# A change to a kernel

A Trainium2 kernel in raw Bass. Each change is traced through the code before it is run; then its result is given, and at the end why.

## The inputs

From the reference program:

~~~python
D_MODEL = 1024
BATCH = 1
SEQ = 256
DEPTH = 2
GRID_W = 64
CTX_LEN = 256
HEAD_DIM = 64
ROPE_BASE = 10000.0
NORM_EPS = 1e-6
GN_EPS = 1e-5
NEG_INF = -1e30
NA_HEADS = D_MODEL // HEAD_DIM // 2
NA_ROWS = 8
NA_COLS = 16
RET_HEADS = D_MODEL // HEAD_DIM // 2
RET_CHUNK = 128
W_A = NA_HEADS * HEAD_DIM
W_B = RET_HEADS * HEAD_DIM
AB_SPLITS = (W_A, 2 * W_A, 3 * W_A, 3 * W_A + W_B, 3 * W_A + 2 * W_B, 3 * W_A + 3 * W_B)
AB_IN = 3 * W_A + 4 * W_B
AB_OUT = W_A + W_B
SWA_Q_HEADS = D_MODEL // HEAD_DIM
SWA_KV_HEADS = 4
SWA_WINDOW = 128
SWA_Q_W = SWA_Q_HEADS * HEAD_DIM
SWA_KV_W = SWA_KV_HEADS * HEAD_DIM
SWA_IN = SWA_Q_W + 2 * SWA_KV_W
SWA_OUT = SWA_Q_W
PEER_HEADS = 8
PEER_KEYS = 128
PEER_EXPERTS = PEER_KEYS * PEER_KEYS
PEER_TOPK = 16
PEER_QDIM = 256
PEER_BLOCK = 128
kernel_name = 'hybrid_na_retention_swa_peer'
_drawn_inputs = setup_inputs
def setup_inputs(seed: int = 0) -> dict:
    key = jax.random.key(seed)
    ks = jax.random.split(key, 24)
    f32 = jnp.float32
    n_even = (DEPTH + 1) // 2
    n_odd = DEPTH // 2
    nrm = lambda k, shape, s: jax.random.normal(k, shape, f32) * s
    base_decay = jnp.log(-jnp.log1p(-jnp.power(2.0, -5.0 - jnp.arange(RET_HEADS, dtype=f32))))
    return {
        'x': nrm(ks[0], (BATCH, SEQ, D_MODEL), 1.0),
        'c': nrm(ks[1], (BATCH, D_MODEL), 1.0),
        'ctx': nrm(ks[2], (BATCH, CTX_LEN, D_MODEL), 1.0),
        'c_ctx': nrm(ks[3], (D_MODEL,), 1.0),
        'mod_w': nrm(ks[4], (DEPTH, D_MODEL, 6 * D_MODEL), D_MODEL ** -0.5),
        'mod_b': nrm(ks[5], (DEPTH, 6 * D_MODEL), 0.02),
        'norm1_g': 1.0 + nrm(ks[6], (DEPTH, D_MODEL), 0.02),
        'norm2_g': 1.0 + nrm(ks[7], (DEPTH, D_MODEL), 0.02),
        'ab_w_in': nrm(ks[8], (n_even, D_MODEL, AB_IN), D_MODEL ** -0.5),
        'ab_w_out': nrm(ks[9], (n_even, AB_OUT, D_MODEL), AB_OUT ** -0.5),
        'na_q_norm': 1.0 + nrm(ks[10], (n_even, HEAD_DIM), 0.02),
        'na_k_norm': 1.0 + nrm(ks[11], (n_even, HEAD_DIM), 0.02),
        'na_rpb': nrm(ks[12], (n_even, NA_HEADS, 2 * NA_ROWS - 1, 2 * NA_COLS - 1), 0.1),
        'ret_log_decay': base_decay[None, None, :] + nrm(ks[13], (n_even, 2, RET_HEADS), 0.05),
        'swa_w_in': nrm(ks[14], (n_odd, D_MODEL, SWA_IN), D_MODEL ** -0.5),
        'swa_w_out': nrm(ks[15], (n_odd, SWA_OUT, D_MODEL), SWA_OUT ** -0.5),
        'swa_q_norm': 1.0 + nrm(ks[16], (n_odd, HEAD_DIM), 0.02),
        'swa_k_norm': 1.0 + nrm(ks[17], (n_odd, HEAD_DIM), 0.02),
        'swa_sink': nrm(ks[18], (n_odd, SWA_Q_HEADS), 0.5),
        'peer_w_q': nrm(ks[19], (DEPTH, D_MODEL, PEER_HEADS * PEER_QDIM), D_MODEL ** -0.5),
        'peer_sub_keys': nrm(ks[20], (DEPTH, PEER_HEADS, 2, PEER_KEYS, PEER_QDIM // 2), (PEER_QDIM // 2) ** -0.5),
        'peer_u': nrm(ks[21], (DEPTH, PEER_EXPERTS, D_MODEL), D_MODEL ** -0.5),
        'peer_v': nrm(ks[22], (DEPTH, PEER_EXPERTS, D_MODEL), 0.5),
    }
def setup_inputs(seed=0):
    import zlib
    import numpy as np
    out = dict(_drawn_inputs(seed))
    spreads = {}
    factors = {'na_q_norm': 5.492,
     'na_k_norm': 4.765,
     'na_rpb': 3.386,
     'swa_q_norm': 8.0,
     'swa_k_norm': 8.0,
     'swa_sink': 8.0}
    for name, (base, spread) in spreads.items():
        noise = np.random.default_rng([zlib.crc32(name.encode()), seed]).standard_normal(out[name].shape)
        drawn = base * np.exp(spread * noise) if base else spread * noise
        out[name] = __import__('jax').numpy.asarray(drawn.astype(out[name].dtype))
    for name, factor in factors.items():
        out[name] = (out[name] * factor).astype(out[name].dtype)
    return out
~~~

## The kernel

This version passes the check below. Parts that the changes do not touch are left out, as marked.

~~~python
from contextlib import ExitStack
import numpy as np
import concourse.bass as bass
from concourse import mybir
ALU = mybir.AluOpType
ACT = mybir.ActivationFunctionType
AX = mybir.AxisListType.X
F32 = mybir.dt.float32
U32 = mybir.dt.uint32
P = 128
D = 1024
KC = D // P
TOK = 256
NT = 2 * TOK // P
HD = 64
GRID_W = 64
NA_ROWS, NA_COLS = 8, 16
WINDOW = 128
NEG = -1e30
LOWEST = -3.4e38
HEADS0 = 8
HEADS1, KV1 = 16, 4
BLK = 512
NW = 5
PH = 8
TOPK = 16
NU = 7
NV = 7
NV1 = NV + 3
NR = 4
PAIR = 2 * TOPK
LAG = PAIR + 4
ACT_AFTER, DVE_AFTER = 1, 2
T_ID = 0
T_ROPE = T_ID + P
T_DIST = T_ROPE + 2 * 96
T_IOTA = T_DIST + 2 * TOK
T_PERM = T_IOTA + TOPK
T_SUM4 = T_PERM + P
T_MASK = T_SUM4 + 2
T_END = T_MASK + 7 * P
# ... lines 42 to 60 left out
def bias_places():
    rows = TOK // GRID_W
    kr = min(NA_ROWS, rows)
    t = np.arange(TOK)
    r, c = t // GRID_W, t % GRID_W
    r0 = np.clip(r - kr // 2, 0, rows - kr)
    c0 = np.clip(c - NA_COLS // 2, 0, GRID_W - NA_COLS)
    dr = r[None, :] - r[:, None] + NA_ROWS - 1
    dc = c[None, :] - c[:, None] + NA_COLS - 1
    inside = ((r[None] >= r0[:, None]) & (r[None] < r0[:, None] + kr)
              & (c[None] >= c0[:, None]) & (c[None] < c0[:, None] + NA_COLS))
    return dr, np.where(inside, dc, 2 * NA_COLS - 1)
def spread(costs, first, last):
    total, at, out = sum(costs), 0.0, []
    for c in costs:
        out.append(first + int(at / total * (last - first)))
        at += c
    return out
def backbone(nc, a, out):
    with ExitStack() as ctx:
        def sb(name, shape, dt=F32):
            return ctx.enter_context(nc.sbuf_tensor(name, shape, dt))
        def sem(name):
            return ctx.enter_context(nc.semaphore(name))
        PASS = [(0, [2, 3]), (0, [0, 1]), (1, [0]), (1, [1])]
        NORM = [(0, [2, 3]), (0, [0, 1]), (1, [2, 3]), (1, [0]), (1, [1])]
        KIND0 = ["q", "k", "v", "rq", "rk", "rv", "gate"]
        UNITS, U_OF = [], []
# ... lines 89 to 99 left out
        P_OF = [(U_OF[0][0], U_OF[0][1] - 2)] + U_OF[1:]
        NORMED, TURNED = ("q", "k", "kv"), ("q", "k", "kv", "rq", "rk")
        normed = [sum(u[3] in NORMED for u in UNITS[:n]) for n in range(len(UNITS) + 1)]
        turned = [sum(u[3] in TURNED for u in UNITS[:n]) for n in range(len(UNITS) + 1)]
        ITEMS, I_OF = [], []
# ... lines 105 to 108 left out
        EARLY, LATE = 2, 3
        LAST_I = [I_OF[n][1] for n in (0, 1, LATE, 4)]
        J_OF = [0, 1, 3, 4, 5]
        KEYS1 = [2, 3, 0, 1]
        LATE_S = [(0, 1), (6, 7)]
        XN_OF = np.cumsum([0] + [len(tl) for _, tl in NORM]).tolist()
        T_OF = np.cumsum([0] + [len(tl) for _, tl in PASS]).tolist()
        TILE = [(l, t) for l, tl in PASS for t in tl]
        RET = [0, HEADS0, 3 * HEADS0]
        RMS = {k: n for n, k in enumerate([("n1", 0), ("n2", 0), ("n2", 1), ("n1", 1), ("n2", 2), ("n2", 3), ("n1", 2),
                                           ("n1", 3), ("n1", 4), ("n2", 4), ("n2", 5)])}
        ROW = {k: n for n, k in enumerate([(p, w) for p in range(4) for w in ("g1", "A2", "sh2", "g2")
                                           if (p, w) != (3, "g2")])}
        VEC = {"g1": 2, "sh2": 3, "A2": 4, "g2": 5}
        X = sb("resid", [P, NT, D])
        W = sb("wring", [P, NW, 1024])
        G2 = sb("g2_row", [P, D])
        TB = sb("table", [P, T_MASK])
        VC = sb("vec_cols", [P, P])
        MC = [sb(f"mod_cols{l}", [P, 48, 2]) for l in range(2)]
        SC = sb("silu_c", [P, KC, 32])
        gains = sb("gains", [P, 4, HD])
        LG = sb("log_gamma", [P, 4, 16])
# ... lines 132 to 137 left out
        TOPV = sb("top_vals", [P, 3, 16, TOPK])
        TOPI = sb("top_idx", [P, 3, 16, TOPK], U32)
        IDX = sb("idx", [P, NR, TOPK], U32)
        BEST = sb("best", [P, NR, TOPK])
        EXPS = sb("exps", [P, NR, TOPK])
        EZ = sb("exp_sum", [P, 3, NR])
        ri = sb("route_idx", [P, 3, TOPK], U32)
        rf = sb("route_idx_f", [P, 4, TOPK])
        rc = sb("route_cand", [P, 2, TOPK * TOPK])
        av_ = sb("act_w", [P, 3, 2, TOPK])
        spread_w = sb("spread_w", [P, 2, 1024 + 32])
        w_turned = sb("w_turned", [P, 2, PAIR])
        idx_turned = sb("idx_turned", [P, 3, PAIR], U32)
        UB = sb("u_rows", [P, NU, D])
        VB = sb("v_rows", [P, NV, D])
        H2 = sb("h2", [P, 3, D])
        AR = sb("arena", [P, 18432])
        PS = ctx.enter_context(nc.psum_tensor("ps", [P, 8, 512], F32))
        ident = TB[:, T_ID:T_ID + P]
        perm = TB[:, T_PERM:T_SUM4]
        def view(a0, n, pattern, **k):
            return AR[:, a0:a0 + n].rearrange(pattern, **k)
        QA = view(0, 2048, "p (w c n) -> p w c n", w=2, c=4)
        KA = view(2048, 4096, "p (w c n) -> p w c n", w=2, c=4)
        VA = view(6144, 4096, "p (w t n) -> p w t n", w=2, t=NT)
        SK = view(0, 2048, "p (h n) -> p h n", h=16)
        K1T = view(2048, 2048, "p (c n) -> p c n", c=4)
        V1 = view(4096, 1024, "p (t n) -> p t n", t=NT)
        MASK = AR[:, 5120:5120 + 7 * P]
        Q1T = view(6144, 2048, "p (t c n) -> p t c n", t=2, c=8)
        O = view(10240, 2048, "p (t n) -> p t n", t=2)
        XN = O
        HT = view(12288, 2048, "p (k n) -> p k n", k=KC)
        M0 = 14336
        SQ = view(M0, 1024, "p (b n) -> p b n", b=2)
        QN = view(M0 + 1024, 1024, "p (b n) -> p b n", b=2)
        T1, T2 = AR[:, M0 + 2048:M0 + 2560], AR[:, M0 + 2560:M0 + 3072]
        PB = view(M0, 1024, "p (b n) -> p b n", b=2)
        PT = view(M0 + 1024, 1024, "p (b k n) -> p b k n", b=2, k=4)
        NB = view(M0 + 2048, 2048, "p (b t n) -> p b t n", b=2, t=2)
        ST = view(M0, 2048, "p (b w n) -> p b w n", b=2, w=2)
        DC = view(M0 + 2048, 1024, "p (w n) -> p w n", w=2)
        DT = view(M0 + 3072, 1024, "p (w n) -> p w n", w=2)
        DC0 = UB[:, 0:4, :].rearrange("p b (h n) -> p (b h) n", h=2)
        OC = view(M0, 1024, "p (t n) -> p t n", t=2)
        ROWS0 = {"g1": VB[:, 2, :], "A2": VB[:, 3, :], "sh2": VB[:, 4, :], "g2": G2[:, :]}
        G1 = [ROWS0["g1"], AR[:, M0:M0 + 1024], AR[:, 8192:9216], AR[:, M0:M0 + 1024]]
        YT = view(M0 + 1024, 1024, "p (b n) -> p b n", b=2)
        A2 = [ROWS0["A2"], AR[:, M0 + 2048:M0 + 3072], AR[:, 9216:10240], AR[:, M0 + 2048:M0 + 3072]]
        SH2 = [ROWS0["sh2"]] + [AR[:, M0 + 3072:M0 + 4096]] * 3
        def MR(l, b):
            return VB[:, b % 2, 0:512] if l == 0 else AR[:, M0 + 2048 + 512 * (b % 2):M0 + 2560 + 512 * (b % 2)]
        def MP(l, b):
            return PS[:, 6 if l == 0 and b >= 4 else b % 2, :]
        def MT(l):
            return PS[:, 7 if l == 0 else 5, :]
        QTB = view(M0, 512, "p (b n) -> p b n", b=2)
        rest_s = view(M0 + 512, 2 * P, "p (e n) -> p e n", e=2)
        HELD = range(4, 12)
        held_s = H2[:, 2, :].rearrange("p (m n) -> p m n", n=P)
        HELD_SLOTS = [16 * k + j for k in range(3, 7) for j in (4, 8)]
        ld_tab, ld_c, ld_x, ld_row, ld_g = sem("ld_tab"), sem("ld_c"), sem("ld_x"), sem("ld_row"), sem("ld_g")
        setup_t, setup_sc, sc_zero, dv = sem("setup_t"), sem("setup_sc"), sem("sc_zero"), sem("dve_chain")
        ld_mask = sem("ld_mask")
        lg_e, lg_done = sem("lg_e"), sem("lg_done")
        w_in = [sem(f"w_in{i}") for i in range(NW)]
        mod_mm, mod_row, mod_tr, mc_done = sem("mod_mm"), sem("mod_row"), sem("mod_tr"), sem("mc_done")
        row_mm, row_ev = sem("row_mm"), sem("row_ev")
        n_ms, n_rt, n_rs = sem("n_ms"), sem("n_rt"), sem("n_rs")
        n1_xn, n1_tr, n1_ev = sem("n1_xn"), sem("n1_tr"), sem("n1_ev")
        pr_half, pr_mm, pr_free, pr_sq, pr_ms = sem("pr_half"), sem("pr_mm"), sem("pr_free"), sem("pr_sq"), sem("pr_ms")
        pr_rt, pr_qn, pr_tr, pr_ev, pr_gate, pr_key = sem("pr_rt"), sem("pr_qn"), sem("pr_tr"), sem("pr_ev"), sem("pr_gate"), sem("pr_key")
        at_s, at_max, at_exp, at_tr = sem("at_s"), sem("at_max"), sem("at_exp"), sem("at_tr")
        at_pT, at_pv, at_o = sem("at_pT"), sem("at_pv"), sem("at_o")
        at_d, at_a = sem("at_d"), sem("at_a")
        nb_in = [sem(f"nb_in{i}") for i in range(2)]
# ... lines 214 to 216 left out
        sk_in, n2_h, n2_tr, n2_ev = sem("sk_in"), sem("n2_h"), sem("n2_tr"), sem("n2_ev")
        held = sem("held")
        pq_mm, pq_ev, ps_mm, tp_done = sem("pq_mm"), sem("pq_ev"), sem("ps_mm"), sem("tp_done")
        routed, exps_done = sem("routed"), sem("exps_done")
        u_in = [sem(f"u_in{i}") for i in range(NU)]
# ... lines 222 to 226 left out
        def group(kind, l, n, b, split, freed):
            for half in range(2):
                for part in range(2):
                    blocks.append(((kind, n, b, half, part), kind, l, b, split, half, part, freed[half]))
        for n in range(4):
            group("mod", 0, 0, n, "K", [(mod_mm, 2 * n + 1), (mod_mm, 2 * n + 2)])
        def in_groups(j, units):
            u0, u1 = U_OF[j]
            for g in dict.fromkeys(UNITS[u][1] for u in range(*units)):
                last = max(u for u in range(u0, u1) if UNITS[u][1] == g)
                group("in", UNITS[u0][0], j, g, "K", [(pr_half, last + 1), (pr_mm, last + 1)])
        def out_groups(p):
            nt, o0 = len(PASS[p][1]), 2 * T_OF[p]
            for b in range(2):
                group("out", PASS[p][0], p, b, "K", [(op_half, o0 + nt * (b + 1)), (op_mm, o0 + nt * (b + 1))])
            for b in range(4):
                group("wq", PASS[p][0], p, b, "C", [(pq_mm, 16 * p + 4 * b + 2), (pq_mm, 16 * p + 4 * b + 4)])
# ... lines 244 to 258 left out
        OUT = [[(0, 1), (0, 0), (1, 0), (1, 1)] if len(tl) == 2 else [(0, 0), (1, 0)] for _, tl in PASS]
        ROWS_IN_OUT = [[], ["A2", "sh2"], [], ["A2", "sh2"]]
        def w_wait(eng, key):
            n = place[key]
            eng.wait_ge(w_in[n % NW], 16 * (n // NW + 1))
            return W[:, n % NW, :].rearrange("p (k n) -> p k n", k=4 if key[0] == "wq" else 2)
        def c_norm(j):
            return [2.0] + [0.5 * len(NORM[j][1])] * 4
        def c_proj(j):
            u0, u1 = U_OF[j]
            return [3.3, 3.9] * (u1 - u0) + [0.5] * 2
        def c_attn(n):
            i0, i1 = I_OF[n]
            return [2.9] * (i1 - i0) + [1.0] * 2
        def c_ret(p):
            return [4.0] * (HEADS0 + 1) + [2.0]
        def c_out(p):
            nt = len(PASS[p][1])
            return [1.8] + [0.5, 0.5, 3.3, 4.7] * nt + [3.3, 4.7] * nt
        def c_prep(p):
            nt = len(PASS[p][1])
            return [2.5] + [0.5] * (4 * nt) + [1.95 * nt] * 16 + [0.5]
        def table_of(*parts):
            out = {}
            for costs, first, last in parts:
                for s in spread(costs, first, last):
                    out[s] = out.get(s, 0) + 1
            return out
# ... lines 287 to 290 left out
        WINDOWS = [(0, 4), (4, 6)]
        READY = [1 + 4 * len(tl) + 5 for _, tl in PASS]
        BESIDE = {0: table_of((c_prep(0)[READY[0]:], 1, 34), (c1[:-12], 34, 14 * TOPK + 8),
# ... lines 294 to 297 left out
        def chain(*steps):
            for s in steps:
                yield from s
        def beside(main, other):
            for _ in main:
                next(other, None)
                yield
            for _ in other:
                yield
        def ready(p, steps):
            for _ in range(READY[p]):
                next(steps)
            return steps
        def steps_at(T0, slot, steps):
            for _ in range(BESIDE[T0].get(slot, 0)):
                next(steps)
        SPLIT = 4 * S1
# ... lines 315 to 325 left out
        def v_place(s):
            return V_AT[s]
        def v_buffer(n):
            if n < NV:
                return VB[:, n, :]
            if n >= NV1:
                return UB[:, n - NV1, :]
            return (H2[:, 0, :], X[:, 2, :], X[:, 3, :])[n - NV]
        def unit_col(s):
            i = s % PAIR
            return 8 * (i % 4) + i // 4
        block = ctx.enter_context(nc.Block())
        @block.sync
        def _(sp):
            sp.dma_start(TB[:, :], a["table"][:, 0:T_MASK]).then_inc(ld_tab, 16)
            sm = W[:, 4, :]
            sp.dma_start(sm[0:96, 0:P], a["mod_b"].rearrange("l (j p) -> (l j) p", p=P)).then_inc(ld_row, 16)
# ... lines 343 to 370 left out
        def _(pool):
            def gather(table, index, rows, landed):
                nc.gpsimd.indirect_dma_start(
                    out=rows, out_offset=None, in_=table,
                    in_offset=bass.IndirectOffsetOnAxis(ap=index, axis=0)).then_inc(landed, 16)
            def u_gather(l, slot):
                g, j = divmod(slot, TOPK)
                if j == 0:
                    pool.wait_ge(routed, g + 1)
                if slot >= NU:
                    pool.wait_ge(u_dot, slot - NU + 1)
                if slot == SPLIT:
                    pool.wait_ge(v_used, SPLIT // 2)
                gather(a[f"peer_u{l}"], IDX[:, g % NR, j:j + 1], UB[:, slot % NU, :], u_in[slot % NU])
# ... lines 385 to 410 left out
        def _(pe):
            def turn(dst, src, n=P):
                return nc.tensor.transpose(dst, src, ident[0:n, 0:n])
# ... lines 414 to 429 left out
            def mod_turn(l, b):
                if l == 1 and b == 0:
                    pe.wait_ge(row_ev, ROW[1, "g2"] + 1)
                pe.wait_ge(mod_row, 12 * l + b + 1)
                for jj in range(4):
                    j = 4 * b + jj
                    mm = nc.tensor.matmul(MT(l)[:, 2 * j:2 * j + 2], MR(l, b)[:, jj * P:(jj + 1) * P],
                                          TB[:, T_SUM4:T_MASK], start=True, stop=True)
                mm.then_inc(mod_tr, 1)
# ... lines 439 to 451 left out
            def norm1(j):
# ... lines 453 to 455 left out
                pe.wait_ge(n1_xn, XN_OF[j + 1])
                pe.wait_ge(*[(mc_done, 1), (tp_done, 16), (tp_done, 32), (pr_ev, turned[U_OF[2][1]]),
                             (pr_ev, turned[U_OF[3][1]])][j])
                if j == 4:
# ... lines 460 to 470 left out
            def proj(j):
                u0, u1 = P_OF[j]
                pe.wait_ge(n1_ev, 4 * min(j, 4) + 4)
                if j:
                    done = (0, 1, 2, 2, 2, 3)[j]
                    pe.wait_ge(pq_ev, 16 * done)
                    pe.wait_ge(tp_done, 16 * done)
                    pe.wait_ge(row_ev, ROW[done - 1, "g2"] + 1)
                if j == 4:
# ... lines 480 to 518 left out
            def keep_busy(bank):
                nc.tensor.matmul(PS[:, bank, TOK:2 * TOK], ident, TB[:, T_DIST:T_DIST + TOK], start=True, stop=True)
# ... lines 521 to 594 left out
            def rows2():
                pe.wait_ge(at_o, I_OF[EARLY][1])
                for which in ("g1", "A2", "sh2"):
                    row(2, which)
                    yield
            def row_g2(p):
                row(p, "g2")
                yield
            def gate_piece(k):
                u = P_OF[0][1] + k // 2
                half = k % 2
                if k == 0:
                    pe.wait_ge(mc_done, 2)
                for c in range(4):
                    if c % 2 == 0:
                        w = w_wait(pe, ("in", 0, UNITS[u][1], half, c // 2))
                    mm = nc.tensor.matmul(PS[:, 6 + k // 2, :], HT[:, 4 * half + c, k // 2 * P:(k // 2 + 1) * P], w[:, c % 2, :],
                                          start=half + c == 0, stop=half + c == 4)
                mm.then_inc((pr_half, pr_mm)[half], 1)
# ... lines 614 to 639 left out
            def ret(p):
# ... lines 641 to 643 left out
                for h in range(HEADS0 + 1):
# ... lines 645 to 656 left out
                    if h >= 1:
                        m = h - 1
                        pe.wait_ge(rt_m, RET[p] + per * h)
                        for t in range(2):
                            todo = [(w, e, (2 if (p == 0 or w == 1) else 0) + e) for w in range(per) for e in range(2)]
                            for n, (w, e, kt) in enumerate(todo):
                                mm = nc.tensor.matmul(PS[:, 4 + t, m * HD:(m + 1) * HD],
                                                      ST[:, m % 2, w, e * TOK + t * P:e * TOK + t * P + P],
                                                      VA[:, 1, kt, m * HD:(m + 1) * HD], start=n == 0, stop=n == len(todo) - 1)
                        mm.then_inc(rt_pv, 1)
                    yield
                yield
            def outp(p):
                l, tl = PASS[p]
                nt, t0 = len(tl), T_OF[p]
                pe.wait_ge(at_o, LAST_I[p])
                if p == 1:
# ... lines 674 to 677 left out
                for u, (b, e) in enumerate(OUT[p]):
                    t = tl[e]
                    if u < nt:
                        if l == 0:
                            pe.wait_ge(rt_o, 2 * p + u + 1)
                        for q in range(2):
                            n = 2 * u + q
                            if n >= 2:
                                pe.wait_ge(op_ev, 2 * t0 + n - 1)
                            for c in range(4):
                                mm = turn(PS[:, 2 + q, c * P:(c + 1) * P], O[:, t % 2, (4 * q + c) * P:(4 * q + c + 1) * P])
                            mm.then_inc(op_tr, 1)
                            yield
                        pe.wait_ge(op_ev, 2 * (t0 + u + 1))
                    if u == 0 and p == 0:
                        pe.wait_ge(row_ev, ROW[0, "sh2"] + 1)
                    if u >= 2:
                        pe.wait_ge(op_x, 2 * t0 + u - 1)
                    for half in range(2):
                        for k in range(4):
# ... lines 698 to 707 left out
            def prep(p):
                l, tl = PASS[p]
                nt, t0 = len(tl), T_OF[p]
                yield
                pe.wait_ge(op_x, 2 * (t0 + nt))
                for n in range(4 * nt):
                    t, q = t0 + n // 4, n // 2 % 2
                    pe.wait_ge(n2_h, t + 1)
                    if n >= 2:
                        pe.wait_ge(n2_ev, 4 * t0 + n - 1)
                    if n % 2 == 0:
                        for c in range(4):
# ... lines 720 to 724 left out
                    yield
                pe.wait_ge(n2_ev, 4 * (t0 + nt))
                pe.wait_ge(sk_in, 16 * min(p + 1, 3))
                lo = (tl[0] % 2) * P
                for hp in range(17):
                    if hp < 16:
                        n = 16 * p + hp
                        if hp >= 2:
                            pe.wait_ge(pq_ev, n - 1)
                        for k in range(KC):
                            if k % 4 == 0:
                                w = w_wait(pe, ("wq", p, hp // 4, hp % 4 // 2, k // 4))
                            mm = nc.tensor.matmul(PS[:, hp % 2, 0:nt * P], w[:, k % 4, (hp % 2) * P:(hp % 2 + 1) * P],
                                                  HT[:, k, lo:lo + nt * P], start=k == 0, stop=k == KC - 1)
                        mm.then_inc(pq_mm, 1)
                    if hp >= 1:
                        m = hp - 1
                        pe.wait_ge(pq_ev, 16 * p + m + 1)
                        if m >= 2:
                            pe.wait_ge(tp_done, 16 * p + m - 1)
                        apart = p == 0 and m in HELD
                        if apart and m - 2 in HELD:
                            pe.wait_ge(held, m - 2 - HELD[0] + 1)
                        for e in range(nt):
                            mm = nc.tensor.matmul(PS[:, (4 if apart and e else 2) + m % 2, e * P:(e + 1) * P], QTB[:, m % 2, e * P:(e + 1) * P],
                                                  SK[:, m, :], start=True, stop=True)
                        mm.then_inc(ps_mm, 1)
                    yield
            def gathers(T0, T1_, steps):
                for slot in range(S1 * T0, S1 * T1_ + LAG):
                    steps_at(T0, slot, steps)
                    s = slot - LAG
                    if s < S1 * T0 or s % 2 == 0:
                        continue
                    if s % S1 == 1 and s > 1:
                        pe.wait_ge(tile_added, s // S1)
                    if s % PAIR == 1:
                        pe.wait_ge(sw_ready, s // PAIR + 1)
# ... lines 763 to 788 left out
        def _(act):
            def load_bias(h):
                act.dma_start(NB[:, h % 2, :, 0:TOK], a["nab"][h].rearrange("(t p) n -> p t n", p=P)).then_inc(nb_in[h % 2], 16)
            def root(which, n, tl):
                act.wait_ge(n_ms, RMS[which, n] + 1)
                lo, hi = tl[0], tl[-1] + 1
                nc.scalar.activation(st[:, 2, lo:hi], st[:, 1, lo:hi], ACT.Sqrt).then_inc(n_rt, 1)
            def ada(l, bs):
                for b in bs:
                    yield
                    act.wait_ge(mod_mm, 24 * l + 2 * b + 2)
                    if b >= 2:
                        act.wait_ge(mod_tr, 12 * l + b - 1)
                    nc.scalar.activation(MR(l, b), MP(l, b), ACT.Copy).then_inc(mod_row, 1)
                    yield
                yield
            def norm1(j):
                l, tl = NORM[j]
                root("n1", j, tl)
                if j == 1:
                    act.wait_ge(ld_x, 16)
                act.wait_ge(n_rs, RMS["n1", j] + 1)
                for t in tl:
                    nc.scalar.activation(XN[:, t % 2, :], X[:, t, :], ACT.Copy, scale=st[:, 3, t:t + 1]).then_inc(n1_xn, 1)
                yield
                for m in range(4):
                    yield
            def proj(j):
# ... lines 817 to 819 left out
                if j == 5:
                    act.wait_ge(ps_mm, 48)
                for u in range(u0, u1 + 2):
                    if u < u1 and j != 4:
# ... lines 824 to 901 left out
            def rows2():
                for _ in range(3):
                    yield
            def row_g2(p):
                yield
            def ret0():
                for e in range(2):
                    act.wait_ge(pr_mm, P_OF[0][1] + e + 1)
                    nc.scalar.activation(O[:, e, 512:1024], PS[:, 6 + e, :], ACT.Silu).then_inc(pr_free, 1)
                row0("g1")
                for k, t in enumerate((1, 0)):
                    act.wait_ge(rt_var, k + 1)
                    nc.scalar.activation(gst[:, 2, t, :], gst[:, 1, t, :], ACT.Sqrt).then_inc(rt_sd, 1)
                    if k == 0:
                        row0("A2")
                        row0("sh2")
                yield
            def row0(which):
                n = ROW[0, which]
                bank = (0, 6)[n % 2]
                act.wait_ge(row_mm, n + 1)
                nc.scalar.activation(ROWS0[which], PS[:, bank:bank + 2, :].rearrange("p b n -> p (b n)"), ACT.Copy).then_inc(row_ev, 1)
            def ret(p):
                dist = TB[:, T_DIST:T_DIST + 2 * TOK]
                act.wait_ge(lg_done, 1)
                for h in range(HEADS0 + 1):
# ... lines 928 to 945 left out
            def outp(p):
                l, tl = PASS[p]
                nt, t0 = len(tl), T_OF[p]
                yield
                for u, (b, e) in enumerate(OUT[p]):
                    t = tl[e]
                    for n in range(2 * u, 2 * u + 2) if u < nt else ():
                        q = n % 2
                        act.wait_ge(op_tr, 2 * t0 + n + 1)
                        if n == 0 and p < 3:
                            act.dma_start(SK, a["subk"][l]).then_inc(sk_in, 16)
                        nc.scalar.activation(HT[:, 4 * q:4 * q + 4, (t % 2) * P:(t % 2 + 1) * P],
                                             PS[:, 2 + q, :].rearrange("p (c n) -> p c n", c=4), ACT.Copy).then_inc(op_ev, 1)
                        if p == 0 and n == 1:
                            row0("g2")
                        yield
                    yield
                    if u == 3:
                        root("n2", t0, tl[0:1])
                    yield
            def prep(p):
                l, tl = PASS[p]
                nt, t0 = len(tl), T_OF[p]
                root("n2", t0 + nt - 1, tl[-1:])
                yield
                for n in range(4 * nt):
                    e, q = n // 4, n // 2 % 2
                    t = tl[e]
                    act.wait_ge(n2_tr, 4 * t0 + n + 1)
                    if n % 2 == 0:
                        nc.scalar.activation(HT[:, 4 * q:4 * q + 4, (t % 2) * P:(t % 2 + 1) * P],
                                             PS[:, 2 + n % 2, :].rearrange("p (c n) -> p c n", c=4), ACT.Copy).then_inc(n2_ev, 1)
                    else:
                        nc.scalar.activation(H2[:, (t0 + e) % 3, q * 512:(q + 1) * 512], PS[:, 2 + n % 2, :], ACT.Copy)\
                          .then_inc(n2_ev, 1)
                    yield
                for hp in range(17):
                    if hp < 16:
                        act.wait_ge(pq_mm, 16 * p + hp + 1)
                        if hp >= 2:
                            act.wait_ge(ps_mm, 16 * p + hp - 1)
                        nc.scalar.activation(QTB[:, hp % 2, 0:nt * P], PS[:, hp % 2, 0:nt * P], ACT.Copy).then_inc(pq_ev, 1)
                    if p == 0 and hp - 1 in HELD:
                        m = hp - 1
                        act.wait_ge(ps_mm, m + 1)
                        nc.scalar.activation(held_s[:, m - HELD[0], :], PS[:, 4 + m % 2, P:2 * P], ACT.Copy).then_inc(held, 1)
                    yield
            def exps(g):
                act.wait_ge(routed, g + 1)
                if g >= NR:
                    act.wait_ge(w_ready, (g - NR) // 2 + 1)
                nc.scalar.activation(EXPS[:, g % NR, :], BEST[:, g % NR, :], ACT.Exp, bias=EZ[:, 0, g % NR:g % NR + 1],
                                     accum_out=EZ[:, 1, g % NR:g % NR + 1]).then_inc(exps_done, 1)
            def spread_out(b):
                act.wait_ge(w_ready, b + 1)
                if b == 0:
                    act.wait_ge(sw_zero, 1)
                if b >= 2:
                    act.wait_ge(v_used, (b - 1) * PAIR // 2)
                for k in range(4):
                    into = spread_w[32 * k:32 * k + 32, b % 2, 8 * k:8 * k + 1024].rearrange("p (q x) -> p q x", q=4)[:, :, 0:232:33]
                    ins = nc.scalar.activation(into, w_turned[32 * k:32 * k + 32, b % 2, :].rearrange("p (q r) -> p q r", q=4), ACT.Copy)
                ins.then_inc(sw_ready, 1)
            def gathers(T0, T1_, steps):
# ... lines 1010 to 1046 left out
        def _(v):
            count = [0]
            def link(ins):
                count[0] += 1
                ins.then_inc(dv, 1)
                v.wait_ge(dv, count[0])
            def rms(which, n, tl, junk):
                for t in tl:
                    ins = nc.vector.tensor_tensor_reduce(junk(t), X[:, t, :], X[:, t, :], 1.0, 0.0, ALU.mult, ALU.add,
                                                         st[:, 0, t:t + 1])
                link(ins)
                lo, hi = tl[0], tl[-1] + 1
                nc.vector.tensor_scalar(st[:, 1, lo:hi], st[:, 0, lo:hi], 1.0 / D, 1e-6, ALU.mult, ALU.add).then_inc(n_ms, 1)
                v.wait_ge(n_rt, RMS[which, n] + 1)
                nc.vector.reciprocal(st[:, 3, lo:hi], st[:, 2, lo:hi]).then_inc(n_rs, 1)
                v.wait_ge(n_rs, RMS[which, n] + 1)
            def row(dst, p, which):
                n = ROW[p, which]
                v.wait_ge(row_mm, n + 1)
                nc.vector.tensor_copy(dst, PS[:, 4:6, :].rearrange("p b n -> p (b n)")).then_inc(row_ev, 1)
            def mod_cols(l, b0, b1):
                v.wait_ge(mod_tr, 12 * l + b1)
                j0, j1 = 4 * b0, 4 * b1
                link(nc.vector.tensor_tensor(MC[l][:, j0:j1, :], MT(l)[:, 2 * j0:2 * j1].rearrange("p (j c) -> p j c", c=2),
                                             VC[:, 48 * l + j0:48 * l + j1].unsqueeze(2).broadcast_to([P, j1 - j0, 2]), ALU.add))
                for at, gn in ((8, 96 + 8 * l), (32, 112 + 8 * l)):
                    if not j0 <= at < j1:
                        continue
                    ins = nc.vector.scalar_tensor_tensor(
                        out=MC[l][:, at:at + 8, :], in0=MC[l][:, at:at + 8, :], scalar=1.0,
                        in1=VC[:, gn:gn + 8].unsqueeze(2).broadcast_to([P, 8, 2]), op0=ALU.add, op1=ALU.mult)
                ins.then_inc(mc_done, 1)
            def ada(l, bs):
                for _ in range(2 * len(bs)):
                    yield
                mod_cols(l, bs[0], bs[-1] + 1)
                yield
# ... lines 1084 to 1102 left out
            def decay_arg(p, h):
                dist = TB[:, T_DIST:T_DIST + 2 * TOK]
                n = HEADS0 * p + h
                arg = DC0[:, h, :] if p == 0 else DT[:, 0, :]
                if p == 1:
                    v.wait_ge(rt_exp, n)
                elif h >= 1:
                    v.wait_ge(rt_arg, h)
                nc.vector.tensor_scalar(arg, dist, 0.0, LG[:, 0, h:h + 1], ALU.max, ALU.mult)
                link(nc.vector.tensor_scalar(DT[:, 1, :], dist, 0.0, LG[:, 1, 8 + h:9 + h], ALU.min, ALU.mult))
                nc.vector.tensor_tensor(arg, arg, DT[:, 1, :], ALU.add).then_inc(rt_arg, 1)
            def part_a(u):
                n = normed[u]
                nh = 4 if UNITS[u][3] == "kv" else 8
                v.wait_ge(pr_sq, n + 1)
                if nh < 8:
                    nc.vector.memset(nst[:, n % 2, 2, nh:8], 1.0)
                link(nc.vector.tensor_reduce(nst[:, n % 2, 2, 0:nh], SQ[:, n % 2, 0:nh * HD].rearrange("p (h d) -> p h d", d=HD),
                                             AX, ALU.add))
                nc.vector.tensor_scalar(nst[:, n % 2, 0, :], nst[:, n % 2, 2, :], 1.0 / HD, 1e-6, ALU.mult, ALU.add)\
                  .then_inc(pr_ms, 1)
            def free_psum(u, ins):
                ins.then_inc(pr_free, 1)
                v.wait_ge(pr_free, u + 1)
            def heads(x):
                return x.rearrange("p (h d) -> p h d", d=HD)
            def rotated(src, nh, t):
                r0 = T_ROPE + 96 * t
                cos = TB[:, r0:r0 + 32].unsqueeze(1).unsqueeze(1).broadcast_to([P, nh, 2, 32])
                nsin = TB[:, r0 + 32:r0 + 64].unsqueeze(1).broadcast_to([P, nh, 32])
                sin = TB[:, r0 + 64:r0 + 96].unsqueeze(1).broadcast_to([P, nh, 32])
                s4 = src.rearrange("p (h e d) -> p h e d", e=2, d=32)
                t1 = T1[:, 0:nh * HD].rearrange("p (h e d) -> p h e d", e=2, d=32)
                t2 = T2[:, 0:nh * HD].rearrange("p (h e d) -> p h e d", e=2, d=32)
                nc.vector.tensor_tensor(t1, s4, cos, ALU.mult)
                nc.vector.tensor_tensor(t2[:, :, 0, :], s4[:, :, 1, :], nsin, ALU.mult)
                return nc.vector.tensor_tensor(t2[:, :, 1, :], s4[:, :, 0, :], sin, ALU.mult)
# ... lines 1140 to 1303 left out
            def rows2():
                row(G1[2], 2, "g1")
                yield
                row(A2[2], 2, "A2")
                yield
                row(SH2[2], 2, "sh2")
                yield
            def row_g2(p):
                v.wait_ge(tile_added, 2 * p)
                row(G2[:, :], p, "g2")
                yield
# ... lines 1315 to 1355 left out
                def centred(t):
                    link(nc.vector.tensor_reduce(gst[:, 0, t, :], heads(PS[:, 4 + t, :]), AX, ALU.add))
                    link(nc.vector.tensor_scalar(gst[:, 0, t, :], gst[:, 0, t, :], 1.0 / HD, None, ALU.mult))
                    link(nc.vector.tensor_tensor(heads(OC[:, t, :]), heads(PS[:, 4 + t, :]),
                                                 gst[:, 0, t, :].unsqueeze(2).broadcast_to([P, 8, HD]), ALU.subtract))
                def variance(t):
                    link(nc.vector.tensor_tensor(DT[:, 0, :], OC[:, t, :], OC[:, t, :], ALU.mult))
                    link(nc.vector.tensor_reduce(gst[:, 3, t, :], heads(DT[:, 0, :]), AX, ALU.add))
                    nc.vector.tensor_scalar(gst[:, 1, t, :], gst[:, 3, t, :], 1.0 / HD, 1e-5, ALU.mult, ALU.add).then_inc(rt_var, 1)
                def gated(t, k):
                    oc = heads(OC[:, t, :])
                    v.wait_ge(rt_sd, 2 * p + k + 1)
                    link(nc.vector.reciprocal(gst[:, 3, t, :], gst[:, 2, t, :]))
                    link(nc.vector.tensor_tensor(oc, oc, gst[:, 3, t, :].unsqueeze(2).broadcast_to([P, 8, HD]), ALU.mult))
                    nc.vector.tensor_tensor(O[:, t, 512:1024], OC[:, t, :], O[:, t, 512:1024], ALU.mult).then_inc(rt_o, 1)
# ... lines 1371 to 1377 left out
            def outp(p):
                l, tl = PASS[p]
                nt, t0 = len(tl), T_OF[p]
                v.wait_ge(at_tr, LAST_I[p])
                if p in (1, 3):
# ... lines 1383 to 1385 left out
                for u, (b, e) in enumerate(OUT[p]):
# ... lines 1387 to 1390 left out
                    if u == 3:
                        norm2(p, 0)
                    v.wait_ge(op_mm, 2 * t0 + u + 1)
                    xs = X[:, t, b * BLK:(b + 1) * BLK]
                    link(nc.vector.tensor_tensor(YT[:, u % 2, :], PS[:, u % 2, :], G1[p][:, b * BLK:(b + 1) * BLK], ALU.mult))
                    nc.vector.tensor_tensor(xs, xs, YT[:, u % 2, :], ALU.add).then_inc(op_x, 1)
                    v.wait_ge(op_x, 2 * t0 + u + 1)
                    for which in ROWS_IN_OUT[p][u:u + 1]:
                        row({"A2": A2[p], "sh2": SH2[p]}[which], p, which)
                    yield
            def norm2(p, e):
                T, t = T_OF[p] + e, PASS[p][1][e]
                h2 = H2[:, T % 3, :]
                v.wait_ge(row_ev, ROW[p, "g2" if p == 0 else "sh2"] + 1)
                if T >= 3:
                    v.wait_ge(u_dot, S1 * (T - 2))
                rms("n2", T, [t], lambda t: h2)
                link(nc.vector.scalar_tensor_tensor(out=h2, in0=X[:, t, :], scalar=st[:, 3, t:t + 1],
                                                    in1=A2[p], op0=ALU.mult, op1=ALU.mult))
                nc.vector.tensor_tensor(h2, h2, SH2[p], ALU.add).then_inc(n2_h, 1)
                v.wait_ge(n2_h, T + 1)
            def prep(p):
                l, tl = PASS[p]
                nt, t0 = len(tl), T_OF[p]
                norm2(p, nt - 1)
                yield
                for n in range(4 * nt):
                    yield
                for hp in range(17):
                    if hp >= 1:
                        m = hp - 1
                        v.wait_ge(ps_mm, 16 * p + m + 1)
                        todo = [(PS[:, 2 + m % 2, e * P:(e + 1) * P], TOPV[:, (t0 + e) % 3, m, :], TOPI[:, (t0 + e) % 3, m, :],
                                 rest_s[:, e, :]) for e in range(1 if p == 0 and m in HELD else nt)]
                        for s, tv, ti, sp_ in todo:
                            ins = nc.vector.max(tv[:, 0:8], s)
                        link(ins)
                        for s, tv, ti, sp_ in todo:
                            nc.vector.max_index(ti[:, 0:8], tv[:, 0:8], s)
                            ins = nc.vector.match_replace(sp_, tv[:, 0:8], s, LOWEST)
                        link(ins)
                        for s, tv, ti, sp_ in todo:
                            ins = nc.vector.max(tv[:, 8:16], sp_)
                        link(ins)
                        for s, tv, ti, sp_ in todo:
                            ins = nc.vector.max_index(ti[:, 8:16], tv[:, 8:16], sp_)
                        ins.then_inc(tp_done, 1)
                        v.wait_ge(tp_done, 16 * p + m + 1)
                    yield
            def held_top(m):
                s, tv, ti, sp_ = held_s[:, m - HELD[0], :], TOPV[:, 1, m, :], TOPI[:, 1, m, :], rc[:, 0, 0:P]
                v.wait_ge(held, m - HELD[0] + 1)
                link(nc.vector.max(tv[:, 0:8], s))
                nc.vector.max_index(ti[:, 0:8], tv[:, 0:8], s)
                link(nc.vector.match_replace(sp_, tv[:, 0:8], s, LOWEST))
                link(nc.vector.max(tv[:, 8:16], sp_))
                link(nc.vector.max_index(ti[:, 8:16], tv[:, 8:16], sp_))
            def route_in_parts(g):
                T, h = divmod(g, 8)
                vals, idx = TOPV[:, T % 3, 2 * h:2 * h + 2, :], TOPI[:, T % 3, 2 * h:2 * h + 2, :]
                best = BEST[:, g % NR, :]
                if g >= 1:
                    v.wait_ge(routed, g)
                if g >= NR:
                    v.wait_ge(exps_done, g - NR + 1)
                nc.vector.tensor_copy(rf[:, 0:2, :], idx)
                cand = rc[:, 0, :].rearrange("p (i j) -> p i j", j=TOPK)
                link(nc.vector.tensor_tensor(cand, vals[:, 0, :].unsqueeze(2).broadcast_to([P, TOPK, TOPK]),
                                             vals[:, 1, :].unsqueeze(1).broadcast_to([P, TOPK, TOPK]), ALU.add))
                link(nc.vector.max(best[:, 0:8], rc[:, 0, :]))
                yield
                nc.vector.tensor_scalar(EZ[:, 0, g % NR:g % NR + 1], best[:, 0:1], -1.0, None, ALU.mult)
                nc.vector.max_index(ri[:, 0, 0:8], best[:, 0:8], rc[:, 0, :])
                link(nc.vector.match_replace(rc[:, 1, :], best[:, 0:8], rc[:, 0, :], LOWEST))
                link(nc.vector.max(best[:, 8:16], rc[:, 1, :]))
                yield
                link(nc.vector.max_index(ri[:, 0, 8:16], best[:, 8:16], rc[:, 1, :]))
                nc.vector.tensor_single_scalar(ri[:, 1, :], ri[:, 0, :], 4, ALU.logical_shift_right)
                link(nc.vector.tensor_single_scalar(ri[:, 2, :], ri[:, 0, :], TOPK - 1, ALU.bitwise_and))
                link(nc.vector.tensor_copy(rf[:, 2:4, :], ri[:, 1:3, :]))
                yield
                for p in range(2):
                    oh = rc[:, p, :].rearrange("p (s k) -> p s k", k=TOPK)
                    ins = nc.vector.tensor_tensor(oh, rf[:, 2 + p, :].unsqueeze(2).broadcast_to([P, TOPK, TOPK]),
                                                  TB[:, T_IOTA:T_PERM].unsqueeze(1).broadcast_to([P, TOPK, TOPK]), ALU.is_equal)
                link(ins)
                for p in range(2):
                    oh = rc[:, p, :].rearrange("p (s k) -> p s k", k=TOPK)
                    ins = nc.vector.tensor_tensor(oh, oh, rf[:, p, :].unsqueeze(1).broadcast_to([P, TOPK, TOPK]), ALU.mult)
                link(ins)
                yield
                link(nc.vector.tensor_reduce(rf[:, 2:4, :], rc[:, :, :].rearrange("p b (s k) -> p b s k", k=TOPK), AX, ALU.add))
                nc.vector.scalar_tensor_tensor(out=IDX[:, g % NR, :], in0=rf[:, 2, :], scalar=float(P), in1=rf[:, 3, :],
                                               op0=ALU.mult, op1=ALU.add).then_inc(routed, 1)
# ... lines 1485 to 1492 left out
            def route(g):
                for _ in route_in_parts(g):
                    pass
# ... lines 1496 to 1522 left out
            def ready_and_route(p):
                steps = prep(p)
                for _ in range(READY[p] - 2):
                    next(steps)
                route(8 * T_OF[p])
                return steps
            def gathers(T0, T1_, steps):
                for slot in range(S1 * T0, S1 * T1_ + LAG):
                    steps_at(T0, slot - DVE_AFTER, steps)
                    if slot % TOPK == 1 and S1 * T0 + TOPK < slot <= S1 * T1_ + 1:
                        weigh(slot // TOPK - 1)
                    if slot % S1 == LAG and slot - S1 >= S1 * T0 and slot < S1 * T1_:
                        add_tile(slot // S1 - 1)
                    if slot >= S1 * T1_:
                        continue
                    g, j = divmod(slot, TOPK)
                    if slot % S1 == 0:
                        v.wait_ge(n2_ev, 4 * (slot // S1 + 1))
                    v.wait_ge(u_in[slot % NU], 16 * (slot // NU + 1))
                    if j == 0 and g >= 2:
                        v.wait_ge(act_done, g - 1)
                    nc.vector.tensor_tensor_reduce(UB[:, slot % NU, :], UB[:, slot % NU, :], H2[:, g // 8 % 3, :], 1.0, 0.0,
                                                   ALU.mult, ALU.add, av_[:, 0, g % 2, j:j + 1]).then_inc(u_dot, 1)
                    if slot in HELD_SLOTS:
                        held_top(HELD[HELD_SLOTS.index(slot)])
                    if slot - S1 * T0 < 2:
                        next(steps)
                    if slot == S1 * T0 + 2:
                        parts = route_in_parts(8 * T0 + 1)
                    if S1 * T0 + 2 <= slot < S1 * T0 + 7:
                        next(parts)
                    if g + 2 < 8 * T1_:
                        if j == TOPK - 5:
                            parts = route_in_parts(g + 2)
                        if j >= TOPK - 5:
                            next(parts)
                assert next(steps, "end") == "end"
                add_tile(T1_ - 1)
            v.wait_ge(setup_t, 1)
            link(nc.vector.tensor_copy(VC[:, :], PS[:, 6, 0:P]))
# ... lines 1563 to 1581 left out
_INS = ["x", "c", "ctx", "c_ctx", "mod_w", "mod_b", "norm1_g", "norm2_g", "ab_w_in", "ab_w_out", "na_q_norm",
        "na_k_norm", "ret_log_decay", "swa_w_in", "swa_w_out", "swa_q_norm", "swa_k_norm", "swa_sink",
        "peer_w_q"]
def kernel(**inputs):
# ... lines 1586 to 1600 left out
    for name, arr in laid.items():
        arr = np.ascontiguousarray(arr)
        arrays[f"in_{name}"] = arr
        aps[name] = nc.dram_tensor(f"in_{name}", arr.shape, mybir.dt.from_np(arr.dtype), kind="ExternalInput").ap()
    out = nc.dram_tensor("out_0", (1, TOK, D), F32, kind="ExternalOutput").ap()
# ... lines 1606 to 1609 left out
~~~

## The check

Each version is built for the chip and then run in the instruction-level simulator with its race detector on. The run must end, and the outputs must be finite and agree with the reference within bounds. A version can fail by a data race, a semaphore race, a deadlock, NaN or inf, wrong values, a read of memory that it has not written, or a refusal by the build. The simulator fills memory that was never written with NaN and refuses most reads of bytes that still belong to an earlier tile.

## Change 1, to the kernel above

~~~diff
--- before.py
+++ after.py
@@ -195,6 +195,10 @@
         rest_s = view(M0 + 512, 2 * P, "p (e n) -> p e n", e=2)
         HELD = range(4, 12)
         held_s = H2[:, 2, :].rearrange("p (m n) -> p m n", n=P)
+        HELD0 = range(8, 16)
+        held0_s = AR[:, M0 + 3072:M0 + 4096].rearrange("p (m n) -> p m n", n=P)
+        HELD0_SLOTS = [37, 40, 50, 54, 66, 70, 82, 86]
+        HELD_COUNT = [sum((m in HELD) + (m in HELD0) for m in range(n + 1)) for n in range(16)]
         HELD_SLOTS = [16 * k + j for k in range(3, 7) for j in (4, 8)]
         ld_tab, ld_c, ld_x, ld_row, ld_g = sem("ld_tab"), sem("ld_c"), sem("ld_x"), sem("ld_row"), sem("ld_g")
         setup_t, setup_sc, sc_zero, dv = sem("setup_t"), sem("setup_sc"), sem("sc_zero"), sem("dve_chain")
@@ -742,9 +746,9 @@
                         pe.wait_ge(pq_ev, 16 * p + m + 1)
                         if m >= 2:
                             pe.wait_ge(tp_done, 16 * p + m - 1)
-                        apart = p == 0 and m in HELD
-                        if apart and m - 2 in HELD:
-                            pe.wait_ge(held, m - 2 - HELD[0] + 1)
+                        apart = p == 0 and m >= HELD[0]
+                        if p == 0 and m - 2 >= HELD[0]:
+                            pe.wait_ge(held, HELD_COUNT[m - 2])
                         for e in range(nt):
                             mm = nc.tensor.matmul(PS[:, (4 if apart and e else 2) + m % 2, e * P:(e + 1) * P], QTB[:, m % 2, e * P:(e + 1) * P],
                                                   SK[:, m, :], start=True, stop=True)
@@ -989,6 +993,10 @@
                         m = hp - 1
                         act.wait_ge(ps_mm, m + 1)
                         nc.scalar.activation(held_s[:, m - HELD[0], :], PS[:, 4 + m % 2, P:2 * P], ACT.Copy).then_inc(held, 1)
+                    if p == 0 and hp - 1 in HELD0:
+                        m = hp - 1
+                        act.wait_ge(ps_mm, m + 1)
+                        nc.scalar.activation(held0_s[:, m - HELD0[0], :], PS[:, 2 + m % 2, 0:P], ACT.Copy).then_inc(held, 1)
                     yield
             def exps(g):
                 act.wait_ge(routed, g + 1)
@@ -1420,8 +1428,14 @@
                     if hp >= 1:
                         m = hp - 1
                         v.wait_ge(ps_mm, 16 * p + m + 1)
-                        todo = [(PS[:, 2 + m % 2, e * P:(e + 1) * P], TOPV[:, (t0 + e) % 3, m, :], TOPI[:, (t0 + e) % 3, m, :],
-                                 rest_s[:, e, :]) for e in range(1 if p == 0 and m in HELD else nt)]
+                        todo = [(PS[:, (4 if p == 0 and e and m >= HELD[0] else 2) + m % 2, e * P:(e + 1) * P], TOPV[:, (t0 + e) % 3, m, :], TOPI[:, (t0 + e) % 3, m, :],
+                                 rest_s[:, e, :]) for e in range(nt)
+                                if not (p == 0 and m in (HELD0, HELD)[e])]
+                        if not todo:
+                            nc.vector.tensor_copy(rest_s[:, 1, 0:1], TB[:, 0:1]).then_inc(tp_done, 1)
+                            v.wait_ge(tp_done, 16 * p + m + 1)
+                            yield
+                            continue
                         for s, tv, ti, sp_ in todo:
                             ins = nc.vector.max(tv[:, 0:8], s)
                         link(ins)
@@ -1437,9 +1451,10 @@
                         ins.then_inc(tp_done, 1)
                         v.wait_ge(tp_done, 16 * p + m + 1)
                     yield
-            def held_top(m):
-                s, tv, ti, sp_ = held_s[:, m - HELD[0], :], TOPV[:, 1, m, :], TOPI[:, 1, m, :], rc[:, 0, 0:P]
-                v.wait_ge(held, m - HELD[0] + 1)
+            def held_top(e, m):
+                s = held_s[:, m - HELD[0], :] if e else held0_s[:, m - HELD0[0], :]
+                tv, ti, sp_ = TOPV[:, e, m, :], TOPI[:, e, m, :], rc[:, 0, 0:P]
+                v.wait_ge(held, HELD_COUNT[m])
                 link(nc.vector.max(tv[:, 0:8], s))
                 nc.vector.max_index(ti[:, 0:8], tv[:, 0:8], s)
                 link(nc.vector.match_replace(sp_, tv[:, 0:8], s, LOWEST))
@@ -1544,7 +1559,9 @@
                     nc.vector.tensor_tensor_reduce(UB[:, slot % NU, :], UB[:, slot % NU, :], H2[:, g // 8 % 3, :], 1.0, 0.0,
                                                    ALU.mult, ALU.add, av_[:, 0, g % 2, j:j + 1]).then_inc(u_dot, 1)
                     if slot in HELD_SLOTS:
-                        held_top(HELD[HELD_SLOTS.index(slot)])
+                        held_top(1, HELD[HELD_SLOTS.index(slot)])
+                    if slot in HELD0_SLOTS:
+                        held_top(0, HELD0[HELD0_SLOTS.index(slot)])
                     if slot - S1 * T0 < 2:
                         next(steps)
                     if slot == S1 * T0 + 2:
~~~

### Trace

1. The hunks in order.
 - Setup: new `HELD0 = range(8, 16)`, `held0_s` on `AR[:, M0+3072:M0+4096]`, `HELD0_SLOTS`, `HELD_COUNT`.
 - PE `prep`: for p=0 the second tile's scores go to banks 4/5 for every m>=4, and the `held` wait uses `HELD_COUNT[m-2]`.
 - ACT `prep`: a second copy, of tile 0 from bank 2+m%2 columns 0:P into `held0_s`, increments `held`.
 - DVE `prep`: `todo` drops e=0 for m in 8..15 and e=1 for m in 4..11. An empty `todo` runs a one-column `tensor_copy` into `rest_s` that increments `tp_done`.
 - `held_top(e, m)`: source, TOPV slot and wait depend on e and m.
 - DVE `gathers`: `held_top(0, ...)` at `HELD0_SLOTS`.

2. `HELD_COUNT` by hand: m=4..7 gives 1,2,3,4; m=8..11 gives 6,8,10,12; m=12..15 gives 13,14,15,16. ACT increments in program order. At hp=9 (m=8) the HELD copy comes first (5), then the HELD0 copy (6). The total is 16. ACT is the only incrementer shown, and the Trainium skill's PSUM page calls its queue strict FIFO, so value `HELD_COUNT[m]` means all copies through m are done. No other increment can meet the wait.

3. PE banks. m=3: both tiles in bank 3. m=4: e=0 bank 2, e=1 bank 4. m=12: e=0 bank 2, e=1 bank 4. m=15: banks 3 and 5. Could m=12 overwrite m=10 unread? At m=10, ACT reads both banks and DVE none. PE at m=12 waits `held` >= HELD_COUNT[10] = 10, which covers both copies. Could m=14 overwrite m=12? DVE reads e=1 in bank 4, covered by `tp_done` >= 13; ACT reads e=0 in bank 2, covered by `held` >= 13. For m=6: `tp_done` >= 5 covers DVE in bank 2, `held` >= 1 covers ACT in bank 4. Reuse is fully ordered.

4. Do two readers meet in a bank? m=4..7: DVE bank 2/3, ACT bank 4/5. m=8..11: ACT alone. m=12..15: DVE bank 4/5, ACT bank 2/3. ACT may lag in bank 2 at m=12 or 14 while DVE is on m+1 in the odd banks. DVE cannot reach m+2 before PE writes it, and PE waits for ACT's copy first. At m=7 to 8, DVE reads bank 3 while ACT may already read bank 2. No collision between readers.

5. DVE source for m=12..15: `(4 if p == 0 and e and m >= HELD[0] else 2) + m % 2` gives 4/5 for e=1, as PE wrote. For m<4 it gives 2/3. For p>=1 it is always 2/3, and PE's `apart` is false there. Values match.

6. The empty case, m=8..11: `nc.vector.tensor_copy(rest_s[:, 1, 0:1], TB[:, 0:1])`. TB was loaded long before, both operands are fp32 SBUF [P,1], which is legal on this engine. Earlier writers of `rest_s[:, 1]` (m<=3) were followed by a `tp_done` wait; the next writer (m=12) follows this copy's own wait. The `yield` then `continue` keeps 17 steps for hp, so `assert next(steps, "end") == "end"` still holds.

7. What frees banks 2/3 after m=14, 15? `tp_done` 16 no longer covers ACT's reads, since DVE touches only 4/5 there. Does the next PE writer get ahead of ACT? PE `norm1(1)` has `pe.wait_ge(n1_xn, XN_OF[j + 1])`, that is 4. Those increments come from ACT's XN copies in `norm1(1)`, issued after `prep(0)` on ACT's strict FIFO. The hp=16 copy of m=15 precedes them, and the wait therefore closes the suspicion. The call sites of `keep_busy` are left out.

8. Deadlock check. PE at hp waits for the copies of m-2 = hp-3, which ACT makes at step hp-2 after `pq_mm` hp-1 and `ps_mm` hp-2. Both were incremented by PE in earlier steps. ACT at hp needs `ps_mm` >= hp-1 for QTB, also earlier. DVE at m=8..11 needs only `ps_mm`. No cycle arises.

9. Slot timing. The costs from index 14 of `c_prep(0)` are eleven of 3.9 and one 0.5, total 43.4, spread from 1 to 34: slots 1,3,6,9,12,15,18,21,24,27,30,33 for m=4..15. DVE runs them two slots later, so m=15 is done at 35, and the first `held_top(0, 8)` is at 37. ACT made that copy at about slot 14, so the wait for 6 is met without any later DVE work.

10. Are tile 0's tops ready before routing? `route_in_parts(g + 2)` starts at j=11 of g. Head 4 starts at slot 43 and needs m=8, 9: slots 37, 40. Head 5 at 59: 50, 54. Head 6 at 75: 66, 70. Head 7 at 91: 82, 86. Each is written before it is read, with `link` after the last `max_index`. Heads 0..3 use m=0..7, which DVE still computes for e=0 in `prep`: m=7 at slot 12, and head 3 starts at slot 27. TOPV slot 0 equals T=0, so the index e is right.

11. Scratch `rc[:, 0, 0:P]`. Routing parts run at j=11..15 (and slots 2..6 for g=1). The new calls have j = 5,8,2,6,2,6,2,6 at slots from 37 on, so no part is half done. The last reader of `rc` in routing is a linked `tensor_reduce`. `weigh` runs at j=1, not at these slots; its body is left out. HELD_SLOTS 52,56,68,72,84,88,100,104 share none of the new slots.

12. The bytes of `held0_s`: M0+3072..M0+4096. Sharers are DT, NB buffer 1, and SH2 for passes 1..3. `QTB` and `rest_s` end at M0+768, so `prep(0)` itself is clear. The printed DT users of pass 0 (`variance`, `decay_arg`) finish before `rt_o`, which precedes `op_tr`, `op_x` and then the queries, so ACT's first write at m=8 is ordered after them. SH2[0] is VB row 4.

13. Who writes there next, before slot 86? The cost functions suggest c1 holds norm, proj, attn, ret, outp and part of prep of pass 1; its line is left out. On that reading norm costs 6 and proj about 102 of some 256, over slots 34..232, about 0.77 slot per unit. Attention starts near slot 34+83 = 117. Projection uses SQ, QN, T1 and T2, which end at M0+3072 and touch none of the held bytes. NB buffer 0 overlaps T1/T2, so it cannot be loaded before the last rotation. Unit 9 (the second `rk`) is near cost 71, slot 89, plus DVE's lag of 2: after slot 86. An NB load ordered behind that rotation is behind the last `held_top(0, 15)`. The call of `load_bias(1)` lies in left-out lines; an issue ahead of proj's rotations would race, and the printed lines do not show one.

14. Does a later SH2 or DT write matter? SH2[1] and the `decay_arg` part of DT in `ret(1)` are written by DVE itself, after the linked `held_top`. MR(1, b) ends at M0+3072. These DVE writes close by program order and link.

15. Weighing. Banks, counts, steps, routing deadlines and scratch all agree. The riskiest access is `held0_s` against the NB buffer 1 DMA, closed on the printed evidence by slots ending at 86 ahead of the rotation into T1/T2 that a bias load is expected to follow. The next is ACT's late read of banks 2/3, closed by `pe.wait_ge(n1_xn, XN_OF[j + 1])`. The forecast is a pass, with residual doubt on the unseen bias load.

Verdict before the run: it passes the check (chance of passing: 82 in 100).

### Result

The version passed the check.

## Why change 1 passed

A near version failed with a data race:

~~~text
PsumBankConflict: PSUM bank conflict (core 0): Activation READ(ps) and the earlier DVE READ(ps) both use PSUM bank 2, partitions 0-31, and nothing orders them: the earlier instruction is DVE instruction #364 and engine Activation is only synchronized with DVE instructions through #350.
Prior Instruction I-14629 : DVE Max wait:S[ps_mm]>=13 out=[dt.float32@top_vals_set+448:[[768, 128], [1, 8]]] in=[dt.float32@ps_set+1152:[[4096, 128], [1, 128]]]  update:S[dve_chain]++1
[cut]
~~~

From that version to this one:

~~~diff
--- before.py
+++ after.py
@@ -747,5 +747,5 @@
                         if m >= 2:
                             pe.wait_ge(tp_done, 16 * p + m - 1)
-                        apart = p == 0 and m in HELD
+                        apart = p == 0 and m >= HELD[0]
                         if p == 0 and m - 2 >= HELD[0]:
                             pe.wait_ge(held, HELD_COUNT[m - 2])
@@ -1429,5 +1429,5 @@
                         m = hp - 1
                         v.wait_ge(ps_mm, 16 * p + m + 1)
-                        todo = [(PS[:, 2 + m % 2, e * P:(e + 1) * P], TOPV[:, (t0 + e) % 3, m, :], TOPI[:, (t0 + e) % 3, m, :],
+                        todo = [(PS[:, (4 if p == 0 and e and m >= HELD[0] else 2) + m % 2, e * P:(e + 1) * P], TOPV[:, (t0 + e) % 3, m, :], TOPI[:, (t0 + e) % 3, m, :],
                                  rest_s[:, e, :]) for e in range(nt)
                                 if not (p == 0 and m in (HELD0, HELD)[e])]
~~~

The easiest place to break was m=12..15 of pass 0. There `HELD0` makes ACT copy tile 0's scores out of `PS[:, 2 + m % 2, 0:P]`, while the Vector engine still ranks tile 1 straight from PSUM.

Both engines wait only on `ps_mm`, so nothing orders their reads. In the near version `apart = p == 0 and m in HELD` ended at m=11, so both tiles of m=12 lay in bank 2.

Its message fits. `ps_mm>=13` is m=12. `ps_set+1152` is 2*512+128, which is bank 2, tile 1. `top_vals_set+448` is 256+12*16, which is TOPV slot 1, m=12. The ACT partner is cut off; it is likely the `held0_s` copy of m=12.

The passing version has `apart = p == 0 and m >= HELD[0]`, and `(4 if p == 0 and e and m >= HELD[0] else 2) + m % 2` on the reading side. Tile 1 is then in bank 4/5 and tile 0 in 2/3.

The rule comes from the message and from the Trainium skill's PSUM page: two engines on one bank and quadrant collide, reads against reads and disjoint columns included. Reuse two steps later is held by `pe.wait_ge(held, HELD_COUNT[m - 2])` with `tp_done`.

On a chip. No chip run of this version is shown, and a pass in the simulator leaves that open.

The trace in hindsight. The forecast was right. Steps 4 and 5 decided it: they separate the readers of m=12..15 into banks 4/5 and 2/3, and step 3 orders the reuse.

Step 10 is false in "m=7 at slot 12". By the spread recounted in step 9 (1, 3, 6, 9, 12, ...), m=7 is at slot 9, which the Vector engine runs at 11; slot 12 is m=8. Head 3 still starts at 27, so the conclusion stands.

Step 13 rests on the left-out `c1` line and the unseen place of `load_bias(1)`; its "some 256" and slot 117 are estimates. The pass settles for the checker that no unordered access to `held0_s` was found, but not by which line. Step 15 ranked that access above the bank split, where the near version failed.

To carry over. When a PSUM result that one engine used to read is split between two engines, list the bank of each reader for every loop index, and check that the writer and both readers switch banks under the same condition, since two unordered reads of one bank and quadrant already conflict.
